# A change to a kernel

A Trainium2 kernel in Tile for eight cores. Each change is traced through the code before it is run; then its result is given, and at the end why.

## The inputs

From the reference program:

~~~python
D_MODEL = 1024
BATCH = 1
SEQ = 512
DEPTH = 1
MLA_HEADS = 8
MLA_NOPE_DIM = 64
MLA_ROPE_DIM = 32
MLA_V_DIM = 64
MLA_Q_RANK = 256
MLA_KV_RANK = 128
MOBA_HEADS = 8
MOBA_HEAD_DIM = 64
MOBA_BLOCK = 256
MOBA_TOPK = 3
MOBA_Q_CHUNK = 32
D_FF = 4 * D_MODEL
ROPE_THETA = 10000.0
NORM_EPS = 1e-6
Q_BLOCK = 128
NEG_INF = -1e30
MLA_WIDTH = MLA_HEADS * MLA_V_DIM
MOBA_WIDTH = MOBA_HEADS * MOBA_HEAD_DIM
MIX_WIDTH = MLA_WIDTH + MOBA_WIDTH
IN_COLS = MLA_Q_RANK + MLA_KV_RANK + MLA_ROPE_DIM + 3 * MOBA_WIDTH
kernel_name = 'hymba_mla_moba_sandwich_layer'
_drawn_inputs = setup_float32
def setup_float32(seed: int = 0) -> dict:
    key = jax.random.key(0)
    ks = jax.random.split(key, 14)
    def nrm(k, shape, scale):
        return jax.random.normal(k, shape, jnp.float32) * scale
    def gain(k, n):
        return 1.0 + 0.05 * jax.random.normal(k, (DEPTH, n), jnp.float32)
    return {
        'x': nrm(ks[0], (BATCH, SEQ, D_MODEL), 1.0),
        'attn_pre_g': gain(ks[1], D_MODEL),
        'w_in': nrm(ks[2], (DEPTH, D_MODEL, IN_COLS), D_MODEL ** -0.5),
        'mla_q_norm_g': gain(ks[3], MLA_Q_RANK),
        'w_mla_q_up': nrm(ks[4], (DEPTH, MLA_Q_RANK, MLA_HEADS * (MLA_NOPE_DIM + MLA_ROPE_DIM)), MLA_Q_RANK ** -0.5),
        'mla_kv_norm_g': gain(ks[5], MLA_KV_RANK),
        'w_mla_kv_up': nrm(ks[6], (DEPTH, MLA_KV_RANK, MLA_HEADS * (MLA_NOPE_DIM + MLA_V_DIM)), MLA_KV_RANK ** -0.5),
        'w_out': nrm(ks[7], (DEPTH, MIX_WIDTH, D_MODEL), MIX_WIDTH ** -0.5),
        'attn_post_g': gain(ks[8], D_MODEL),
        'mlp_pre_g': gain(ks[9], D_MODEL),
        'w_up': nrm(ks[10], (DEPTH, D_MODEL, D_FF), D_MODEL ** -0.5),
        'w_down': nrm(ks[11], (DEPTH, D_FF, D_MODEL), D_FF ** -0.5),
        'mlp_post_g': gain(ks[12], D_MODEL),
    }
def setup_float32(seed=0):
    import zlib
    import numpy as np
    out = dict(_drawn_inputs(seed))
    spreads = {}
    factors = {}
    for name, (base, spread) in spreads.items():
        noise = np.random.default_rng([zlib.crc32(name.encode()), seed]).standard_normal(out[name].shape)
        drawn = base * np.exp(spread * noise) if base else spread * noise
        out[name] = __import__('jax').numpy.asarray(drawn.astype(out[name].dtype))
    for name, factor in factors.items():
        out[name] = (out[name] * factor).astype(out[name].dtype)
    return out
def setup_inputs():
    return {k: jnp.asarray(v).astype(jnp.bfloat16) for k, v in setup_float32(0).items()}
~~~

## The kernel

This version passes the check below. Lines that stand in the diff are not repeated here, as marked.

~~~python
import math
import ml_dtypes
import numpy as np
import concourse.bass as bass
from concourse import mybir
BF = mybir.dt.bfloat16
F32 = mybir.dt.float32
ACT = mybir.ActivationFunctionType
ALU = mybir.AluOpType
AX = mybir.AxisListType
GROUPS = [list(range(8))]
EPS = 1e-6
S, D = 512, 1024
def input_shard_spec():
    eight = ("core_a", "core_b", "hbm")
    return {
        "x": (None, eight, None),
        "w_mla_q_up": (None, None, eight),
        "w_mla_kv_up": (None, None, eight),
        "w_up": (None, None, eight),
        "w_down": (None, eight, None),
    }
def _tables():
    bf = ml_dtypes.bfloat16
    ident = np.eye(128, dtype=np.float32)
    q = np.arange(128)
    mask_n = np.where(q[None, :] <= q[:, None], 0.0, -1e30).astype(np.float32)
    mask_t = mask_n.T.copy()
    rot = np.zeros((128, 128), np.float32)
    for base in (0, 64):
        for i in range(32):
            rot[base + 32 + i, base + i] = -1.0
            rot[base + i, base + 32 + i] = 1.0
    pos = np.arange(S, dtype=np.float32)
    def angles(half):
        inv = (1.0 / (np.float32(10000.0) ** (np.arange(half, dtype=np.float32) / np.float32(half)))).astype(np.float32)
        return pos[:, None] * inv[None, :]
    a64 = angles(32)
    a32 = angles(16)
    p = np.arange(128)
    cosq = np.cos(a64)[:, p % 32].T
    sinq = np.sin(a64)[:, p % 32].T
    tabm = np.concatenate([np.cos(a32)[:, np.arange(32) % 16].T, np.sin(a32)[:, np.arange(32) % 16].T]).astype(bf)
    sel = np.zeros((128, 64), np.float32)
    for k in range(128):
        for h in range(2):
            sel[k, h * 32 + h * 16 + k % 16] = 1.0
    small = np.concatenate([mask_n, mask_t, rot, sel], axis=1).astype(bf)
    rope = np.concatenate([cosq, sinq], axis=1).astype(bf)
    pa = np.arange(128)
    ha, qa, aa = pa // 64, (pa // 16) % 4, pa % 16
# ... lines 52 to 59 stand in the diff
    kr = np.zeros((8, 64, 64), np.float32)
    for r in range(8):
        for t in range(64):
            tok = 64 * r + t
            c, s = np.cos(a32[tok]), np.sin(a32[tok])
            kr[r, t] = np.concatenate([c, c, -s, s])
    return ident.astype(bf), small, rope, tabm, f32, hsel.astype(bf), kr
def kernel(tc, ins, outs):
    nc = tc.nc
    PE, DVE, SC, GP, SP = nc.tensor, nc.vector, nc.scalar, nc.gpsimd, nc.sync
    ET = mybir.EngineType
    out = outs[0][0]
    names = ("ident", "small", "rope", "tabm", "f32", "hsel", "kr")
    ident_d, small_d, rope_d, tabm_d, f32_d, hsel_d, kr_d = (
        nc.inline_tensor(a, name="t_" + n) for n, a in zip(names, _tables())
    )
    def after(inst, earlier):
        tc.add_manual_dep(
            inst.ins,
            earlier.ins.name,
            mybir.DependencyInfo(mybir.DependencyClass.Sync, mybir.DependencyReason.DATA),
            reason="keep the DMA engines free for the exchange",
        )
    with tc.sbuf_pool(name="sb", bufs=1) as sb, tc.psum_pool(name="ps", bufs=8) as ps:
        def T(name, shape, dt=BF):
            return sb.tile(shape, dt, name=name)
        def bank(dt=F32):
            return ps.tile([128, 1024 if dt == BF else 512], dt, name="bank", tag="bank")
        uTo = T("uTo", [128, 8, 64])
        uTg = [T(f"uTg{i}", [128, 8, 4, 64]) for i in range(2)]
        cTo = T("cTo", [128, 4, 64])
        cTg = T("cTg", [128, 8, 4, 64])
# ... lines 92 to 105 stand in the diff
            def exchange(dst, src, **pattern):
                sem = next(sems)
                inc = cc.remote_dma_broadcast_einops(dst, src, remote_sem=sem, **pattern)
                trigger = cc.last_trigger
                cc.wait_inc(sem, inc, acquire=[dst])
# ... lines 111 to 136 stand in the diff
            GP.dma_start(out=g12[10:11, :], in_=ins["mla_kv_norm_g"][0].rearrange("(k p) -> k p", p=128))
            GP.dma_start(out=g12[0:8, :], in_=ins["mlp_pre_g"][0].rearrange("(k p) -> k p", p=128))
            gp2 = T("gp2", [2, 1024])
            GP.dma_start(out=gp2[:, 0:512], in_=ins["attn_post_g"][0].rearrange("(h f) -> h f", h=2))
            GP.dma_start(out=gp2[:, 512:1024], in_=ins["mlp_post_g"][0].rearrange("(h f) -> h f", h=2))
            hsel = T("hsel", [2, 256])
            GP.dma_start(out=hsel[:], in_=hsel_d[:, :])
            epst = T("epst", [128, 1], F32)
            DVE.memset(epst[:], EPS)
            lat = T("lat", [64, 512])
            DVE.memset(lat[:, 384:512], 0.0)
            qT = [T(f"qT{h}", [128, 512]) for h in range(2)]
            kT = [T(f"kT{h}", [128, 512]) for h in range(2)]
            va = [T(f"va{h}", [128, 4, 65]) for h in range(2)]
            dk = [96, 64]
            scale = [96.0**-0.5, 64.0**-0.5]
# ... lines 153 to 179 stand in the diff
                    gT0[:, 4 * i : 4 * i + 4].unsqueeze(2).broadcast_to([128, 4, 64]),
# ... lines 181 to 288 stand in the diff
            lnl = T("lnl", [64, 2], F32)
            SC.activation(lnl[:], ssl[:], ACT.Ln, bias=epst[0:64])
            rl = T("rl", [64, 2], F32)
            SC.activation(rl[:], lnl[:], ACT.Exp, scale=-0.5)
            krr = T("krr", [64, 64], F32)
            DVE.tensor_tensor(krr[:, 0:32], lps[0:64, 384:416], krt[:, 0:32], ALU.mult)
            DVE.tensor_tensor(krr[:, 32:48], lps[0:64, 400:416], krt[:, 32:48], ALU.mult)
# ... lines 296 to 309 stand in the diff
                cTo[:],
                ltp[:, 0:256].rearrange("p (j t) -> p j t", j=4),
                gT1[:, 8:12].unsqueeze(2).broadcast_to([128, 4, 64]),
# ... lines 313 to 318 stand in the diff
                for t in range(2):
# ... lines 320 to 362 stand in the diff
            DVE.tensor_copy(mixT[:].rearrange("p s t -> p (s t)"), xps[:, 0:512])
            sent_m = exchange(mixR[:], mixT[:], rearrange="R p S t -> S p R t")
            wdn = T("wdn", [128, 4, 1024])
            wdn_d = ins["w_down"][0].rearrange("(k p) c -> p k c", p=128)
            for i in range(2):
                d = SP.dma_start(out=wdn[:, 2 * i : 2 * i + 2], in_=wdn_d[:, 2 * i : 2 * i + 2])
                if i == 0:
                    after(d, sent_m)
            gpost = []
            for n in range(2):
                gps = bank()
                PE.matmul(gps[:], hsel[:, 128 * n : 128 * n + 128], gp2[:, 512 * n : 512 * n + 512], start=True, stop=True)
                g = T(f"gpost{n}", [128, 512])
                SC.activation(g[:], gps[:], ACT.Copy)
                gpost.append(g)
            yps = bank()
            for r in range(8):
                for h in range(2):
                    PE.matmul(
                        yps[64 * h : 64 * h + 64, :], mixR[:, r, :], wo[:, r, 512 * h : 512 * h + 512], start=r == 0, stop=r == 7
                    )
            ss1 = T("ss1", [128, 1], F32)
            SC.activation(junk[:, 0:512], yps[:], ACT.Square, accum_out=ss1[:])
            ty = T("ty", [128, 512], F32)
            DVE.tensor_tensor(ty[:], yps[:], gpost[0][:], ALU.mult)
            mps1 = bank()
# ... lines 389 to 451 stand in the diff
                for h in range(2):
                    PE.matmul(
                        fps[lo:hi, :], sel[h], yR[q][:, 512 * h : 512 * h + 512], start=h == 0, stop=h == 1, tile_position=(0, lo)
                    )
                ss = T(f"ssf{q}", [128, 1], F32)
                SC.activation(junk[lo:hi, 0:512], fps[lo:hi, :], ACT.Square, scale=r2b[lo:hi], accum_out=ss[lo:hi])
                t = T(f"tf{q}", [128, 512], F32)
                DVE.scalar_tensor_tensor(t[lo:hi, :], fps[lo:hi, :], r2b[lo:hi], gpost[1][lo:hi, :], ALU.mult, ALU.mult)
                return ss, t
            def finish(q, ss, t):
                lo, hi = 32 * q, 32 * q + 32
                mps = bank()
                PE.matmul(mps[lo:hi, 0:1], pair_b[lo:hi, lo:hi], ss[lo:hi], start=True, stop=True)
                r = rsq(f"f{q}", mps[lo:hi, 0:1], lo, hi)
                DVE.scalar_tensor_tensor(oB[q][lo:hi, :], t[lo:hi, :], r[lo:hi], h1b[lo:hi, :], ALU.mult, ALU.add)
                exchange(oG[q][lo:hi], oB[q][lo:hi, :], repeat="R p f -> S p R f")
# ... lines 468 to 482 stand in the diff
~~~

## The check

Each version is built for the chip and then run in the instruction-level simulator with its race detector on. The run must end, and the outputs must be finite and agree with the reference within bounds. A version can fail by a data race, a semaphore race, a deadlock, NaN or inf, wrong values, a read of memory that it has not written, or a refusal by the build. The simulator fills memory that was never written with NaN and refuses most reads of bytes that still belong to an earlier tile. Tile gives a tile its slot at its first write; tiles of one tag take their slots in the order in which the code first writes them, while other ready work may be reordered; a deadlock over slots is found when the kernel is built.

## Change 1, to the kernel above

~~~diff
--- before.py
+++ after.py
@@ -52,8 +52,8 @@
     qb, hb, ab = pa // 32, (pa // 16) % 2, pa % 16
     pair_a = ((qa[:, None] == qa[None, :]) & (aa[:, None] == aa[None, :])) / 1024.0
     pair_b = ((qb[:, None] == qb[None, :]) & (ab[:, None] == ab[None, :])) / 1024.0
-    perm = (ha[:, None] == hb[None, :]) & (qa[:, None] == qb[None, :]) & (aa[:, None] == ab[None, :])
-    f32 = np.concatenate([pair_a, pair_b, perm], axis=1).astype(np.float32)
+    pair_ab = ((qa[:, None] == qb[None, :]) & (aa[:, None] == ab[None, :])) / 1024.0
+    f32 = np.concatenate([pair_a, pair_b, pair_ab], axis=1).astype(np.float32)
     hsel = np.zeros((2, 256), np.float32)
     hsel[ha, pa] = 1.0
     hsel[hb, 128 + pa] = 1.0
@@ -92,14 +92,14 @@
         mixT = T("mixT", [128, 8, 64])
         mixR = T("mixR", [128, 8, 64])
         u2To = T("u2To", [128, 8, 64])
-        u2Tg = [T(f"u2Tg{i}", [128, 8, 4, 64]) for i in range(2)]
+        u2Tg = [T(f"u2Tg{i}", [128, 8, 2, 64]) for i in range(4)]
         yP = [T(f"yP{i}", [128, 1024]) for i in range(4)]
         yR = [T(f"yR{i}", [128, 1024]) for i in range(4)]
         oB = [T(f"oB{i}", [128, 512]) for i in range(4)]
         oG = [T(f"oG{i}", [128, 8, 512]) for i in range(4)]
-        shared = [uTg[0], uTg[1], cTg, mixR, u2Tg[0], u2Tg[1], *yR, *oG]
+        shared = [uTg[0], uTg[1], cTg, mixR, *u2Tg, *yR, *oG]
         with (
-            tc.collective(replica_groups=GROUPS, shared_outs=[t[:] for t in shared], sems=14) as cc,
+            tc.collective(replica_groups=GROUPS, shared_outs=[t[:] for t in shared], sems=18) as cc,
             tc.manual_schedule(engines={ET.PE, ET.SP}),
         ):
             sems = iter(cc.sems)
@@ -111,26 +111,21 @@
                 return trigger
             xn = T("xn", [64, 1024])
             SP.dma_start(out=xn[:], in_=ins["x"][0])
-            g8 = T("g8", [8, 128])
-            SC.dma_start(out=g8[:], in_=ins["attn_pre_g"][0].rearrange("(k p) -> k p", p=128))
             ident_t = T("ident", [128, 128])
             SC.dma_start(out=ident_t[:], in_=ident_d[:, :])
             ident = ident_t[:]
+            g8 = T("g8", [8, 128])
+            SC.dma_start(out=g8[:], in_=ins["attn_pre_g"][0].rearrange("(k p) -> k p", p=128))
             SC.preload_act_table_set("natural_log_exp_and_others")
-            pid = SP.partition_id()
             w_in = ins["w_in"][0].rearrange("(k p) c -> p k c", p=128)
             wlat = T("wlat", [128, 8, 416])
+            for i in range(2):
+                SP.dma_start(out=wlat[:, 4 * i : 4 * i + 4], in_=w_in[:, 4 * i : 4 * i + 4, 0:416])
+            pid = SP.partition_id()
             wqk = T("wqk", [128, 8, 128])
             wv = T("wv", [128, 8, 64])
             SP.dma_start(out=wqk[:, :, 0:64], in_=w_in[:, :, bass.ds(pid * 64 + 416, 64)])
             SP.dma_start(out=wqk[:, :, 64:128], in_=w_in[:, :, bass.ds(pid * 64 + 928, 64)])
-            small = T("small", [128, 448])
-            SP.dma_start(out=small[:], in_=small_d[:, :])
-            mask_n, mask_t, rotm = (small[:, 128 * i : 128 * i + 128] for i in range(3))
-            sel = [small[:, 384:416], small[:, 416:448]]
-            rope = T("rope", [128, 1024])
-            SP.dma_start(out=rope[:], in_=rope_d[:, :])
-            cosq, sinq = rope[:, 0:512], rope[:, 512:1024]
             g12 = T("g12", [12, 128])
             DVE.memset(g12[:], 1.0)
             GP.dma_start(out=g12[8:10, :], in_=ins["mla_q_norm_g"][0].rearrange("(k p) -> k p", p=128))
@@ -153,27 +148,33 @@
             for h in range(2):
                 DVE.memset(kT[h][dk[h] : dk[h] + 1, :], 1.0)
                 DVE.memset(va[h][:, :, 64:65], 1.0)
-            junk = T("junk", [128, 1024], F32)
-            junk2 = T("junk2", [128, 512], F32)
+            junk = T("junk", [128, 512], F32)
+            junk2 = T("junk2", [64, 512], F32)
             gps0 = bank(BF)
             PE.transpose(gps0[:, 0:8], g8[:], ident[0:8, 0:8])
             gT0 = T("gT0", [128, 8], F32)
             DVE.tensor_copy(gT0[:], gps0[:, 0:8])
-            def rsq(name, ms, lo=0, hi=128, power=-0.5):
+            def rsq(name, ms, lo=0, hi=128, power=-0.5, bias=None):
                 ln = sb.tile([128, 1], F32, name=f"ln_{name}")
-                SC.activation(ln[lo:hi], ms, ACT.Ln, bias=epst[lo:hi])
+                SC.activation(ln[lo:hi], ms, ACT.Ln, bias=epst[lo:hi] if bias is None else bias)
                 r = sb.tile([128, 1], F32, name=f"r_{name}")
                 SC.activation(r[lo:hi], ln[lo:hi], ACT.Exp, scale=power)
                 return r
-            ss0 = T("ss0", [64, 1], F32)
-            SC.activation(junk[0:64, :], xn[:], ACT.Square, scale=1.0 / 32.0, accum_out=ss0[:])
-            r0 = rsq("0", ss0[:], 0, 64)
-            u0 = T("u0", [64, 1024])
+            ss0 = T("ss0", [64, 3], F32)
+            SC.activation(junk[0:64, :], xn[:, 0:512], ACT.Square, scale=1.0 / 32.0, accum_out=ss0[:, 0:1])
+            DVE.scalar_tensor_tensor(
+                junk2[:], xn[:, 512:1024], 1.0 / 1024.0, xn[:, 512:1024], ALU.mult, ALU.mult, accum_out=ss0[:, 1:2]
+            )
+            DVE.tensor_scalar(ss0[:, 2:3], ss0[:, 1:2], EPS, None, ALU.add)
+            r0 = rsq("0", ss0[:, 0:1], 0, 64, bias=ss0[:, 2:3])
+            diag = T("diag", [64, 64])
+            DVE.tensor_scalar(diag[:], ident[0:64, 0:64], r0[0:64], None, ALU.mult)
             for i in range(2):
-                DVE.tensor_scalar(u0[:, 512 * i : 512 * i + 512], xn[:, 512 * i : 512 * i + 512], r0[0:64], None, ALU.mult)
-                tp = bank(BF)
+                tp = bank()
                 for k in range(4):
-                    PE.transpose(tp[:, 64 * k : 64 * k + 64], u0[:, 512 * i + 128 * k : 512 * i + 128 * k + 128], ident[0:64, 0:64])
+                    PE.matmul(
+                        tp[:, 64 * k : 64 * k + 64], xn[:, 512 * i + 128 * k : 512 * i + 128 * k + 128], diag[:], start=True, stop=True
+                    )
                 DVE.tensor_tensor(
                     uTo[:, 4 * i : 4 * i + 4],
                     tp[:, 0:256].rearrange("p (k t) -> p k t", k=4),
@@ -181,108 +182,32 @@
                     ALU.mult,
                 )
                 sent_u = exchange(uTg[i][:], uTo[:, 4 * i : 4 * i + 4], repeat="R p k t -> S p R k t")
-            first = SP.dma_start(out=wv[:], in_=w_in[:, :, bass.ds(pid * 64 + 1440, 64)])
+            krt = T("krt", [64, 64], F32)
+            first = SP.dma_start(out=krt[:], in_=kr_d[bass.ds(pid, 1), :, :])
             after(first, sent_u)
-            for i in range(2):
-                SP.dma_start(out=wlat[:, 4 * i : 4 * i + 4], in_=w_in[:, 4 * i : 4 * i + 4, 0:416])
-            krt = T("krt", [64, 64], F32)
-            SP.dma_start(out=krt[:], in_=kr_d[bass.ds(pid, 1), :, :])
+            SP.dma_start(out=wv[:], in_=w_in[:, :, bass.ds(pid * 64 + 1440, 64)])
+            rope = T("rope", [128, 1024])
+            SP.dma_start(out=rope[:], in_=rope_d[:, :])
+            cosq, sinq = rope[:, 0:512], rope[:, 512:1024]
+            small = T("small", [128, 448])
+            SP.dma_start(out=small[:], in_=small_d[:, :])
+            mask_n, mask_t, rotm = (small[:, 128 * i : 128 * i + 128] for i in range(3))
+            sel = [small[:, 384:416], small[:, 416:448]]
             wqu = T("wqu", [128, 2, 128])
             SP.dma_start(out=wqu[:, :, 0:96], in_=ins["w_mla_q_up"][0].rearrange("(k p) c -> p k c", p=128))
             wkvu = T("wkvu", [128, 128])
             SP.dma_start(out=wkvu[:], in_=ins["w_mla_kv_up"][0])
             tabm = T("tabm", [128, 512])
-            SP.dma_start(out=tabm[64:128, :], in_=tabm_d[:, :])
-            f32c = T("f32c", [128, 384], F32)
-            SP.dma_start(out=f32c[:], in_=f32_d[:, :])
-            pair_a, pair_b, perm = (f32c[:, 128 * i : 128 * i + 128] for i in range(3))
-            xo = T("xo", [128, 512])
-            for h in range(2):
-                SP.dma_start(out=xo[64 * h : 64 * h + 64, :], in_=ins["x"][0][:, 512 * h : 512 * h + 512])
-            qps = bank()
+            SP.dma_start(out=tabm[64:96, :], in_=tabm_d[0:32, :])
+            tabs = T("tabs", [128, 512])
+            SP.dma_start(out=tabs[64:96, :], in_=tabm_d[32:64, :])
+            lps = bank()
             for k in range(8):
-                PE.matmul(qps[:], wqk[:, k, :], uTg[k // 4][:, :, k % 4, :], start=k == 0, stop=k == 7)
-            qraw = T("qraw", [128, 512])
-            SC.activation(qraw[:], qps[:], ACT.Copy)
-            t1 = T("t1", [128, 512])
-            t2 = T("t2", [128, 512])
-            DVE.tensor_tensor(t1[:], qps[:], cosq, ALU.mult)
-            vps = bank()
-            for k in range(8):
-                PE.matmul(vps[0:64, :], wv[:, k, :], uTg[k // 4][:, :, k % 4, :], start=k == 0, stop=k == 7)
-                if k == 2:
-                    rps = bank()
-                    PE.matmul(rps[:], rotm, qraw[:], start=True, stop=True)
-                    DVE.tensor_tensor(t2[:], rps[:], sinq, ALU.mult)
-                    DVE.tensor_tensor(qT[1][0:64, :], t1[0:64, :], t2[0:64, :], ALU.add)
-                    DVE.tensor_tensor(kT[1][0:64, :], t1[64:128, :], t2[64:128, :], ALU.add)
-            def v_tiles(h, src, lo):
-                vT = T(f"vT{h}", [128, 512])
-                SC.activation(vT[lo : lo + 64, :], src, ACT.Copy)
-                def transposes():
-                    vtp = bank(BF)
-                    for q in range(4):
-                        PE.transpose(
-                            vtp[:, 64 * q : 64 * q + 64], vT[lo : lo + 64, 128 * q : 128 * q + 128], ident[lo : lo + 64, lo : lo + 64]
-                        )
-                    DVE.tensor_copy(va[h][:, :, 0:64], vtp[:, 0:256].rearrange("p (q d) -> p q d", q=4))
-                return transposes
-            v1_transposes = v_tiles(1, vps[0:64, :], 0)
-            GP.tensor_scalar(wqu[:, :, 96:112], wqu[:, :, 80:96], -1.0, None, ALU.mult)
-            GP.tensor_copy(wqu[:, :, 112:128], wqu[:, :, 64:80])
-            onat = T("onat", [128, 4, 128])
-            class Head:
-                def __init__(self, h):
-                    self.h, self.K = h, dk[h]
-                    self.nm = T(f"nm{h}", [128, 4])
-                    self.b, self.p = [None] * 4, [None] * 4
-                    self.rec = T(f"rec{h}", [128, 4], F32)
-                    self.ops = None
-                def scores(self, i):
-                    h, K, n = self.h, self.K, 128 * (i + 1)
-                    b = self.b[i] = bank()
-                    PE.matmul(b[:, 0:n], qT[h][0:K, n - 128 : n], kT[h][0:K, 0:n], start=True, stop=False)
-                    PE.matmul(b[:, n - 128 : n], ident, mask_n, start=False, stop=True)
-                    DVE.tensor_reduce(self.nm[:, i : i + 1], b[:, 0:n], AX.X, ALU.max, negate=True)
-                def probs(self, i):
-                    h, K, n, b = self.h, self.K, 128 * (i + 1), self.b[i]
-                    q = slice(n - 128, n)
-                    PE.matmul(b[K : K + 1, 0:128], self.nm[:, i : i + 1], ident, start=True, stop=True)
-                    SC.activation(qT[h][K : K + 1, q], b[K : K + 1, 0:128], ACT.Copy)
-                    for j in range(i + 1):
-                        k = slice(128 * j, 128 * j + 128)
-                        PE.matmul(b[:, k], kT[h][0 : K + 1, k], qT[h][0 : K + 1, q], start=True, stop=j < i)
-                    PE.matmul(b[:, q], ident, mask_t, start=False, stop=True)
-                    p = self.p[i] = T(f"pT{h}{i}", [128, n])
-                    SC.activation(p[:], b[:, 0:n], ACT.Exp, scale=scale[h])
-                def values(self, i):
-                    h = self.h
-                    if self.ops is None:
-                        self.ops = bank()
-                    o = self.ops[:, 65 * i : 65 * i + 65]
-                    for j in range(i + 1):
-                        PE.matmul(o, self.p[i][:, 128 * j : 128 * j + 128], va[h][:, j, :], start=j == 0, stop=j == i)
-                def normalize(self, lo, hi):
-                    h = self.h
-                    ov = self.ops[:, 0:260].rearrange("p (i d) -> p i d", i=4)[:, lo:hi]
-                    DVE.reciprocal(self.rec[:, lo:hi], ov[:, :, 64])
-                    DVE.tensor_tensor(
-                        onat[:, lo:hi, 64 * h : 64 * h + 64],
-                        ov[:, :, 0:64],
-                        self.rec[:, lo:hi].unsqueeze(2).broadcast_to([128, hi - lo, 64]),
-                        ALU.mult,
-                    )
-            moba, mla = Head(1), Head(0)
-            for i in (3, 2, 1, 0):
-                moba.scores(i)
-            v1_transposes()
-            lps = bank()
-            def latents(lo, hi):
-                for k in range(lo, hi):
-                    PE.matmul(lps[0:64, 0:416], uTo[:, k, :], wlat[:, k, :], start=k == 0, stop=k == 7)
-            latents(0, 4)
-            moba.probs(3)
-            latents(4, 8)
+                PE.matmul(lps[0:64, 0:416], uTo[:, k, :], wlat[:, k, :], start=k == 0, stop=k == 7)
+            gps1 = bank(BF)
+            PE.transpose(gps1[:, 0:12], g12[:], ident[0:12, 0:12])
+            gT1 = T("gT1", [128, 12], F32)
+            DVE.tensor_copy(gT1[:], gps1[:, 0:12])
             ssl = T("ssl", [64, 2], F32)
             SC.activation(junk[0:64, 0:256], lps[0:64, 0:256], ACT.Square, scale=1.0 / 16.0, accum_out=ssl[:, 0:1])
             SC.activation(junk[0:64, 0:128], lps[0:64, 256:384], ACT.Square, scale=128.0**-0.5, accum_out=ssl[:, 1:2])
@@ -296,14 +221,13 @@
             DVE.tensor_tensor(krr[:, 48:64], lps[0:64, 384:400], krt[:, 48:64], ALU.mult)
             DVE.tensor_tensor(lat[:, 448:480], krr[:, 0:32], krr[:, 32:64], ALU.add)
             DVE.tensor_scalar(lat[:, 0:256], lps[0:64, 0:256], rl[:, 0:1], None, ALU.mult)
-            DVE.tensor_scalar(lat[:, 256:384], lps[0:64, 256:384], rl[:, 1:2], None, ALU.mult)
-            moba.probs(2)
-            moba.values(3)
+            SC.activation(lat[:, 256:384], lps[0:64, 256:384], ACT.Copy, scale=rl[:, 1:2])
+            qps = bank()
+            def project_qk(lo, hi):
+                for k in range(lo, hi):
+                    PE.matmul(qps[:], wqk[:, k, :], uTg[k // 4][:, :, k % 4, :], start=k == 0, stop=k == 7)
+            project_qk(0, 6)
             ltp = bank(BF)
-            gps1 = bank(BF)
-            PE.transpose(gps1[:, 0:12], g12[:], ident[0:12, 0:12])
-            gT1 = T("gT1", [128, 12], F32)
-            DVE.tensor_copy(gT1[:], gps1[:, 0:12])
             for j in range(4):
                 PE.transpose(ltp[:, 64 * j : 64 * j + 64], lat[:, 128 * j : 128 * j + 128], ident[0:64, 0:64])
             DVE.tensor_tensor(
@@ -313,6 +237,12 @@
                 ALU.mult,
             )
             sent_c = exchange(cTg[:], cTo[:], repeat="R p k t -> S p R k t")
+            project_qk(6, 8)
+            qraw = T("qraw", [128, 512])
+            SC.activation(qraw[:], qps[:], ACT.Copy)
+            t1 = T("t1", [128, 512])
+            t2 = T("t2", [128, 512])
+            DVE.tensor_tensor(t1[:], qps[:], cosq, ALU.mult)
             wo = T("wo", [128, 8, 1024])
             wo_d = ins["w_out"][0].rearrange("(t r p) d -> t p r d", t=2, p=64)
             for i in range(2):
@@ -320,43 +250,151 @@
                     d = SP.dma_start(out=wo[64 * t : 64 * t + 64, 4 * i : 4 * i + 4], in_=wo_d[t, :, 4 * i : 4 * i + 4])
                     if i == t == 0:
                         after(d, sent_c)
+            f32c = T("f32c", [128, 384], F32)
+            SP.dma_start(out=f32c[:], in_=f32_d[:, :])
+            pair_a, pair_b, pair_ab = (f32c[:, 128 * i : 128 * i + 128] for i in range(3))
+            xo = T("xo", [128, 512])
+            for h in range(2):
+                SP.dma_start(out=xo[64 * h : 64 * h + 64, :], in_=ins["x"][0][:, 512 * h : 512 * h + 512])
             wup = T("wup", [128, 8, 512])
             wup_d = ins["w_up"][0].rearrange("(k p) c -> p k c", p=128)
             for i in range(2):
                 SP.dma_start(out=wup[:, 4 * i : 4 * i + 4], in_=wup_d[:, 4 * i : 4 * i + 4])
-            moba.probs(1)
-            moba.values(2)
-            moba.probs(0)
-            moba.values(1)
-            moba.values(0)
-            moba.normalize(0, 4)
+            vps = bank()
+            for k in range(8):
+                for e in range(2):
+                    PE.matmul(
+                        vps[64 * e : 64 * e + 64, 0:256],
+                        wv[:, k, :],
+                        uTg[k // 4][:, 4 * e : 4 * e + 4, k % 4, :],
+                        start=k == 0,
+                        stop=k == 7,
+                    )
+                if k == 4:
+                    rps = bank()
+                    PE.matmul(rps[:], rotm, qraw[:], start=True, stop=True)
+                    DVE.tensor_tensor(t2[:], rps[:], sinq, ALU.mult)
+                    DVE.tensor_tensor(qT[1][0:64, :], t1[0:64, :], t2[0:64, :], ALU.add)
+                    DVE.tensor_tensor(kT[1][0:64, :], t1[64:128, :], t2[64:128, :], ALU.add)
+            vT = T("vT", [128, 256])
+            SC.activation(vT[:], vps[:, 0:256], ACT.Copy)
+            GP.tensor_scalar(wqu[:, :, 96:112], wqu[:, :, 80:96], -1.0, None, ALU.mult)
+            GP.tensor_copy(wqu[:, :, 112:128], wqu[:, :, 64:80])
             mq = bank()
             for k in range(2):
                 PE.matmul(mq[:], wqu[:, k, :], cTg[:, :, k, :], start=k == 0, stop=k == 1)
             mk = bank()
-            PE.matmul(mk[:], wkvu[:], cTg[:, :, 2, :], start=True, stop=True)
+            PE.matmul(mk[0:64, :], wkvu[:, 0:64], cTg[:, :, 2, :], start=True, stop=True)
+            mv = bank()
+            for r in range(8):
+                lo = 64 * (r % 2)
+                PE.matmul(
+                    mv[lo : lo + 64, 64 * (r // 2) : 64 * (r // 2) + 64], cTg[:, r, 2, :], wkvu[:, 64:128], start=True, stop=True
+                )
             m1 = T("m1", [128, 512])
             m2 = T("m2", [128, 512])
+            GP.tensor_copy(kT[0][64:96, :].rearrange("p (r t) -> p r t", r=8), cTg[64:96, :, 3, :])
+            SC.activation(m2[64:96, :], mq[96:128, :], ACT.Copy)
             DVE.tensor_tensor(m1[64:96, :], mq[64:96, :], tabm[64:96, :], ALU.mult)
-            DVE.tensor_tensor(m2[64:96, :], mq[96:128, :], tabm[96:128, :], ALU.mult)
             SC.activation(qT[0][0:64, :], mq[0:64, :], ACT.Copy)
             SC.activation(kT[0][0:64, :], mk[0:64, :], ACT.Copy)
-            GP.tensor_copy(kT[0][64:96, :].rearrange("p (r t) -> p r t", r=8), cTg[64:96, :, 3, :])
+            DVE.tensor_tensor(m2[64:96, :], m2[64:96, :], tabs[64:96, :], ALU.mult)
             DVE.tensor_tensor(qT[0][64:96, :], m1[64:96, :], m2[64:96, :], ALU.add)
-            v0_transposes = v_tiles(0, mk[64:128, :], 64)
-            for i in (3, 2, 1, 0):
-                mla.scores(i)
-            v0_transposes()
-            mla.probs(3)
-            mla.probs(2)
-            mla.values(3)
-            mla.probs(1)
-            mla.values(2)
-            mla.normalize(2, 4)
-            mla.probs(0)
-            mla.values(1)
-            mla.values(0)
-            mla.normalize(0, 2)
+            DVE.tensor_copy(va[0][:, :, 0:64], mv[:, 0:256].rearrange("p (q d) -> p q d", q=4))
+            vtp = bank(BF)
+            for q in range(4):
+                e, c = q // 2, q % 2
+                PE.transpose(
+                    vtp[:, 64 * q : 64 * q + 64],
+                    vT[64 * e : 64 * e + 64, 128 * c : 128 * c + 128],
+                    ident[64 * e : 64 * e + 64, 64 * e : 64 * e + 64],
+                )
+            DVE.tensor_copy(va[1][:, :, 0:64], vtp[:, 0:256].rearrange("p (q d) -> p q d", q=4))
+            onat = T("onat", [128, 4, 128])
+            class Head:
+                def __init__(self, h):
+                    self.h, self.K = h, dk[h]
+                    self.nm = T(f"nm{h}", [128, 4])
+                    self.rec = T(f"rec{h}", [128, 4], F32)
+                    self.o = None
+                    self.nat, self.p = {}, {}
+                def scores(self, tiles):
+                    h, K = self.h, self.K
+                    slots = {3: (0, 0), 2: (1, 0), 0: (1, 384), 1: (2, 0)}
+                    banks = {}
+                    for i in tiles:
+                        b, off = slots[i]
+                        if b not in banks:
+                            banks[b] = bank()
+                        n = 128 * (i + 1)
+                        s_ = banks[b][:, off : off + n]
+                        PE.matmul(s_, qT[h][0:K, n - 128 : n], kT[h][0:K, 0:n], start=True, stop=False)
+                        PE.matmul(s_[:, n - 128 : n], ident, mask_n, start=False, stop=True)
+                        DVE.tensor_reduce(self.nm[:, i : i + 1], s_, AX.X, ALU.max, negate=True)
+                def maxima(self, lo, hi):
+                    h, K = self.h, self.K
+                    b = bank()
+                    for i in range(lo, hi):
+                        PE.matmul(b[K : K + 1, 128 * i : 128 * i + 128], self.nm[:, i : i + 1], ident, start=True, stop=True)
+                    SC.activation(qT[h][K : K + 1, 128 * lo : 128 * hi], b[K : K + 1, 128 * lo : 128 * hi], ACT.Copy)
+                def probs(self, lo, hi):
+                    h, K = self.h, self.K
+                    groups = [[0, 1, 2, 3]] if lo == 3 else [[0, 2], [1]]
+                    for js in groups:
+                        b, off = bank(), 0
+                        for j in js:
+                            first = max(lo, j)
+                            n = 128 * (hi - first)
+                            PE.matmul(
+                                b[:, off : off + n],
+                                kT[h][0 : K + 1, 128 * j : 128 * j + 128],
+                                qT[h][0 : K + 1, 128 * first : 128 * hi],
+                                start=True,
+                                stop=j != first,
+                            )
+                            if j == first:
+                                PE.matmul(b[:, off : off + 128], ident, mask_t, start=False, stop=True)
+                            off += n
+                        p = T(f"p{h}{lo}{js[0]}", [128, off])
+                        SC.activation(p[:], b[:, 0:off], ACT.Exp, scale=scale[h])
+                        off = 0
+                        for j in js:
+                            first = max(lo, j)
+                            for i in range(first, hi):
+                                self.p[i, j] = p[:, off + 128 * (i - first) : off + 128 * (i - first) + 128]
+                            off += 128 * (hi - first)
+                def values(self, lo, hi):
+                    h = self.h
+                    b = bank()
+                    for i in range(lo, hi):
+                        o = b[:, 65 * i : 65 * i + 65]
+                        for j in range(i + 1):
+                            PE.matmul(o, self.p[i, j], va[h][:, j, :], start=j == 0, stop=j == i)
+                    ov = b[:, 0:260].rearrange("p (i d) -> p i d", i=4)[:, lo:hi]
+                    DVE.reciprocal(self.rec[:, lo:hi], ov[:, :, 64])
+                    DVE.tensor_tensor(
+                        onat[:, lo:hi, 64 * h : 64 * h + 64],
+                        ov[:, :, 0:64],
+                        self.rec[:, lo:hi].unsqueeze(2).broadcast_to([128, hi - lo, 64]),
+                        ALU.mult,
+                    )
+            moba, mla = Head(1), Head(0)
+            moba.scores((3,))
+            moba.scores((2, 1, 0))
+            moba.maxima(3, 4)
+            mla.scores((3,))
+            moba.probs(3, 4)
+            moba.maxima(0, 3)
+            mla.scores((2, 1, 0))
+            moba.probs(0, 3)
+            moba.values(3, 4)
+            mla.maxima(3, 4)
+            mla.probs(3, 4)
+            mla.maxima(0, 3)
+            moba.values(0, 3)
+            mla.probs(0, 3)
+            mla.values(3, 4)
+            mla.values(0, 3)
             xps = bank(BF)
             for i in (3, 2, 1, 0):
                 PE.transpose(xps[:, 128 * i : 128 * i + 128], onat[:, i, :], ident)
@@ -389,63 +427,67 @@
             PE.matmul(mps1[:, 0:1], pair_a, ss1[:], start=True, stop=True)
             r1 = rsq("1", mps1[:, 0:1])
             h1c = T("h1c", [128, 512])
-            for j in range(2):
-                c = slice(256 * j, 256 * j + 256)
+            h1 = T("h1", [128, 512], F32)
+            for j in range(4):
+                c = slice(128 * j, 128 * j + 128)
                 DVE.scalar_tensor_tensor(h1c[:, c], ty[:, c], r1[:], xo[:, c], ALU.mult, ALU.add)
-            h1 = T("h1", [128, 512], F32)
-            for i in range(2):
                 tp = bank(BF)
-                for j in (2 * i, 2 * i + 1):
-                    PE.transpose(tp[:, 128 * j : 128 * j + 128], h1c[:, 128 * j : 128 * j + 128], ident)
+                PE.transpose(tp[:, 0:128], h1c[:, c], ident)
                 DVE.tensor_tensor(
-                    u2To[:, 4 * i : 4 * i + 4].rearrange("p (j h) t -> p j h t", h=2),
-                    tp[:, 256 * i : 256 * i + 256].rearrange("p (j h t) -> p j h t", j=2, h=2),
-                    gT1[:, 0:8].rearrange("p (h j) -> p j h", h=2)[:, 2 * i : 2 * i + 2].unsqueeze(3).broadcast_to([128, 2, 2, 64]),
+                    u2To[:, 2 * j : 2 * j + 2],
+                    tp[:, 0:128].rearrange("p (h t) -> p h t", h=2),
+                    gT1[:, 0:8].rearrange("p (h j) -> p j h", h=2)[:, j].unsqueeze(2).broadcast_to([128, 2, 64]),
                     ALU.mult,
                 )
-                exchange(u2Tg[i][:], u2To[:, 4 * i : 4 * i + 4], repeat="R p k t -> S p R k t")
+                exchange(u2Tg[j][:], u2To[:, 2 * j : 2 * j + 2], repeat="R p k t -> S p R k t")
             DVE.scalar_tensor_tensor(h1[:], ty[:], r1[:], xo[:], ALU.mult, ALU.add)
+            h1b = T("h1b", [128, 512], F32)
+            for q in range(4):
+                for h in range(2):
+                    SP.dma_start(
+                        out=h1b[32 * q + 16 * h : 32 * q + 16 * h + 16, :], in_=h1[64 * h + 16 * q : 64 * h + 16 * q + 16, :]
+                    )
             ss2 = T("ss2", [128, 1], F32)
             SC.activation(junk[:, 0:512], h1[:], ACT.Square, accum_out=ss2[:])
+            ups = [bank() for _ in range(4)]
+            def up(j, f):
+                for h in range(2):
+                    PE.matmul(
+                        ups[f][:],
+                        wup[:, 4 * h + j, 128 * f : 128 * f + 128],
+                        u2Tg[j][:, :, h, :].rearrange("p r (q a) -> p q r a", q=4),
+                        start=j == h == 0,
+                        stop=j == 3 and h == 1,
+                    )
+            for j in range(2):
+                for f in range(4):
+                    up(j, f)
             mps2 = bank()
-            PE.matmul(mps2[:, 0:1], pair_a, ss2[:], start=True, stop=True)
-            r2a = rsq("2", mps2[:, 0:1], power=-1.0)
-            hps = bank()
-            PE.matmul(hps[:], perm, h1[:], start=True, stop=True)
-            h1b = T("h1b", [128, 512], F32)
-            SC.activation(h1b[:], hps[:], ACT.Copy)
-            r2ps = bank()
-            PE.matmul(r2ps[:, 0:1], perm, r2a[:], start=True, stop=True)
-            r2b = T("r2b", [128, 1], F32)
-            SC.activation(r2b[:], r2ps[:, 0:1], ACT.Copy)
-            ups = [bank() for _ in range(4)]
-            for i in range(2):
-                for f in range(4):
-                    for kp in range(4):
-                        PE.matmul(
-                            ups[f][:],
-                            wup[:, (kp % 2) * 4 + 2 * i + kp // 2, 128 * f : 128 * f + 128],
-                            u2Tg[i][:, :, kp, :].rearrange("p r (q a) -> p q r a", q=4),
-                            start=i == kp == 0,
-                            stop=i == 1 and kp == 3,
-                        )
+            PE.matmul(mps2[:, 0:1], pair_ab, ss2[:], start=True, stop=True)
+            r2b = rsq("2", mps2[:, 0:1], power=-1.0)
+            for f in range(4):
+                for j in range(2, 4):
+                    up(j, f)
             aT = T("aT", [128, 4, 512])
             for f in range(4):
                 rl_ = T(f"relu{f}", [128, 512], F32)
                 SC.activation(rl_[:], ups[f][:], ACT.Relu)
                 DVE.scalar_tensor_tensor(aT[:, f, :], ups[f][:], 0.0, rl_[:], ALU.max, ALU.mult)
-            def down(q):
-                for h in range(2):
-                    dps = bank()
-                    for f in range(4):
-                        PE.matmul(
-                            dps[:], aT[:, f, 128 * q : 128 * q + 128], wdn[:, f, 512 * h : 512 * h + 512], start=f == 0, stop=f == 3
-                        )
-                    if h == 0:
-                        SC.activation(yP[q][:, 0:512], dps[:], ACT.Copy)
-                    else:
-                        DVE.tensor_copy(yP[q][:, 512:1024], dps[:])
-                exchange(yR[q][:], yP[q][:], rearrange="R (S a) f -> S (R a) f")
+            def down(q, h):
+                dps = bank()
+                for f in range(4):
+                    PE.matmul(
+                        dps[:], aT[:, f, 128 * q : 128 * q + 128], wdn[:, f, 512 * h : 512 * h + 512], start=f == 0, stop=f == 3
+                    )
+                c = slice(512 * h, 512 * h + 512)
+                if h == 0:
+                    SC.activation(yP[q][:, c], dps[:], ACT.Copy)
+                else:
+                    DVE.tensor_copy(yP[q][:, c], dps[:])
+                if q == 3:
+                    exchange(yR[q][:, c], yP[q][:, c], rearrange="R (S a) f -> S (R a) f")
+                elif h == 1:
+                    exchange(yR[q][:], yP[q][:], rearrange="R (S a) f -> S (R a) f")
             def reduce(q):
                 lo, hi = 32 * q, 32 * q + 32
                 fps = bank()
@@ -468,15 +510,15 @@
                 ov = out.rearrange("(r q a) (h f) -> q h a r f", r=8, q=4, h=2)[q]
                 for h in range(2):
                     (SP, SC)[h].dma_start(out=ov[h], in_=oG[q][lo + 16 * h : lo + 16 * h + 16])
-            down(0)
-            down(1)
-            down(2)
-            st0 = reduce(0)
-            down(3)
-            finish(0, *st0)
-            st1 = reduce(1)
-            finish(1, *st1)
-            st2 = reduce(2)
-            finish(2, *st2)
-            st3 = reduce(3)
-            finish(3, *st3)
+            st = {}
+            for q in range(4):
+                for h in range(2):
+                    down(q, h)
+                    if q >= 2:
+                        if h == 0:
+                            st[q - 2] = reduce(q - 2)
+                        else:
+                            finish(q - 2, *st[q - 2])
+            for q in (2, 3):
+                st[q] = reduce(q)
+                finish(q, *st[q])
~~~

### Trace

1. Hunks in order.
- Tables: `perm` becomes `pair_ab`.
- Buffers: `u2Tg` is four tiles [128,8,2,64]; `sems` 14 to 18.
- Loads: `ident` before `g8`; `wlat` early; `small`, `rope`, `krt`, `wv`, `f32c`, `xo` later.
- Norm 0: `junk` [128,512], `junk2` [64,512], `ss0` [64,3], `diag`, fp32 `tp` banks.
- Rope table split into `tabm` and `tabs`.
- Latents before q/k; `lat[:, 256:384]` now by ScalarE.
- V of head 1 in two column halves, V of head 0 as `mv`, both head-1 halves transposed into one `vtp`.
- Attention: `scores`, `maxima`, `probs`, `values` regrouped over the "bank" tag.
- MLP: four u2 exchanges, `h1b` by DMA, `pair_ab`; `down(q, h)`, with `yR[3]` sent in halves.

2. Semaphores. Calls of `exchange`: u 2, c 1, mix 1, u2 4, yR for q 0..2 3, yR[3] 2, oG 4. The sum is 17, drawn by `next(sems)` from 18. The old code used 14 of 14. The iterator does not run out, and each exchange still has its own semaphore. One is unused, and no printed line waits on it.

3. Norm 0. Is the sum complete? ScalarE squares columns 0:512 with scale 1/32 into `ss0[:, 0:1]`. VectorE forms x·x/1024 on 512:1024 into column 1, and adds EPS into column 2. `rsq` takes Ln(column 0 + column 2), on 64 partitions throughout. Both VectorE inputs start at partition 0. `xn` chunk [64,128] as lhsT with `diag` [64,64] gives [128,64] = x transposed times r0. For k=0..3 the columns are 0, 64, 128, 192 of an fp32 bank, each group closed. The values differ only by bf16 rounding of r0.

4. Latents. `lps` reads the local `uTo`, written by both loop trips, and `wlat`, loaded before. `gT1` is now written before its use at 8:12. `ACT.Copy, scale=rl[:, 1:2]` uses a [64,1] fp32 SBUF scale, which ScalarE accepts as a pointer operand. `krt` and `kr_d` are both fp32. `project_qk(0, 6)` then `(6, 8)` is one group in `qps`; the `ltp` transposes between them use another bank.

5. Rope of head 0. `tabs[64:96]` holds table rows 32:64, the sines. ScalarE fills `m2[64:96]` from `mq[96:128]`, then VectorE multiplies in place with both inputs starting at 64. `wkvu[:, 0:64]` gives the nope keys. Correct.

6. `mv`. r=0 writes partitions 0:64, columns 0:64; r=3 writes 64:128, columns 64:128; r=7 writes 64:128, columns 192:256. Token 64r+t lands at tile r//2, partition 64(r%2)+t, as `va[0]` expects. Every matmul contracts 128 rows, so only the column tile changes, and the outputs are in different quadrants. Different column tiles may share a bank.

7. `vps`. Groups e=0 and e=1 interleave over k, both with start at k=0. A `first_mm` clears only the quadrants written, 0-1 against 2-3, so neither destroys the other. Contraction is 128 rows. Closed; `vT[64e+d, t]` holds token 256e+t.

8. `vtp`. The lines are
`PE.transpose(vtp[:, 64 * q : 64 * q + 64], vT[64 * e : 64 * e + 64, 128 * c : 128 * c + 128], ident[64 * e : 64 * e + 64, 64 * e : 64 * e + 64])`.
- q=0: e=0, c=0, contraction rows 0:64, output partitions 0:128, bytes 0:128.
- q=1: e=0, c=1, rows 0:64, bytes 128:256.
- q=2: e=1, c=0, rows 64:128, output partitions 0:128, bytes 256:384.
- q=3: e=1, c=1, rows 64:128, bytes 384:512.

Indices agree with token tile q=2e+c. What orders q=1 and q=2 inside the array? The operands start at partition 0 and then 64, so these are two row tiles of 64 rows, both driving all four quadrants of one bank. The Trainium skill's PSUM page says different row tiles cannot access the same bank at the same time, that software must order them, and that such writes raise the collision error. Start and end in program order do not prevent overlap, since matmuls on different row groups run concurrently. Tile gives two TensorE instructions of one tensor queue order only, which is not enough across row tiles. Nothing else stands between q=1 and q=2: `vT` is ready whole after one activation, and no other engine touches `vtp` until the final copy. Disjoint columns do not help, as the rule is by bank and quadrant.

9. Did the removed code have this pair? `v_tiles(h, src, lo)` kept one `lo` for all four transposes of a bank: 0 for head 1 and 64 for head 0, each in its own `vtp`. The two row tiles per bank are new. Elsewhere, `finish(q)` uses row tile 32q with one bank per q. Step 3's K=64 matmuls all start at row 0. Head 1's scores at K=64 and the 128-row mask matmul both include row 0, so they are not disjoint row tiles.

10. Attention. `scores((2,1,0))`: tile 2 takes columns 0:384 of bank 1, tile 1 a second bank, tile 0 columns 384:512 of bank 1; tile 0's start comes after tile 2's group is finished, and same-bank tracking orders it against the reduce. `probs(3,4)`: four blocks of 128, masked at j=3. `probs(0,3)`: j=0 fills 384 columns, j=2 the last 128, then j=1 fills 256 of another bank. Pairs (0,0),(1,0),(2,0),(2,2),(1,1),(2,1) are all defined before `values(0, 3)`. Tile names such as `p100`, `p101`, `p130` are distinct.

11. Bank slots. `qps` stays open across `ltp` only; `vps` across `rps`; four `ups` plus `mps2` make five. No bank's last reader needs a PE instruction behind a ninth first write, so no slot cycle appears.

12. MLP. u2 tile j carries feature chunks j and 4+j; `wup[:, 4 * h + j]` matches. Start is at j=h=0, stop at j=3, h=1. `pair_ab[k, m]` compares `qa` of k with `qb` of m and sums both h, so `r2b` lands directly in layout b. `h1b` rows 32q+16h+a come from 64h+16q+a, the old permutation. `reduce(0)` runs after `down(2, 0)`, when `yR[0]` has been sent by every core; `reduce(3)` follows both halves of `yR[3]`. No core waits on a send behind its own wait.

13. Weighing. Arithmetic, semaphores, slots and first writes hold. One fault remains, at `vtp`: adjacent PE transposes q=1 and q=2 from row tiles 0 and 64 write one bank with nothing ordering them, on every schedule because PE is in program order. The forecast is a PSUM bank conflict reported as a race; the doubt is whether the detector covers two writes by the same engine.

Verdict before the run: it fails with a data race (chance of passing: 30 in 100).

### Result

The version failed with a data race.

~~~text
concourse.bass_interp.WorkerRaceCondition: Worker process crashed during simulation: 1 (exit code 1), 2 (exit code 1), 4 (exit code 1), 5 (exit code 1), 8 (exit code 1)
Worker 1 raised bass_rust.PsumBankConflict: PSUM bank conflict (core 0): PE WRITE(bank_332) and the earlier PE WRITE(bank_332) both use PSUM bank 6, partitions 0-31, and nothing orders them: the earlier instruction is PE instruction #120 and engine PE is only synchronized with PE instructions through #94. PSUM collision: two Tensor Engine matmuls from different row tiles (stationary operands at SBUF partitions 0 and 64, tiling mode 64x128) write the same PSUM bank quadrant (partitions 0-127 and 0-127) without ordering. The PE array runs different row tiles of one tiling mode concurrently; on t [cut]
Prior Instruction I-334 :  PE Matmult out=[dt.bfloat16@bank_332_set+64:[[1024, 128], [1, 64]]] in=[dt.bfloat16@ident_135_set:[[128, 64], [1, 64]], dt.bfloat16@vT_304_set+128:[[256, 64], [1, 128]]] start_tensor_calc=True stop_tensor_calc=True is_transpose=True tile_size=(64, 128) tile_position=(0, 0) ldweights=False  layer=timed_kernel
Current Instruction I-335 :  PE Matmult out=[dt.bfloat16@bank_332_set+128:[[1024, 128], [1, 64]]] in=[dt.bfloat16@ident_135_set+8256:[[128, 64], [1, 64]], dt.bfloat16@vT_304_set+16384:[[256, 64], [1, 128]]] start_tensor_calc=True stop_tensor_calc=True is_transpose=True tile_size=(64, 128) tile_position=(64, 0) ldweights=False  layer=timed_kernel
Prior Instruction Traceback:
File "kernel.py", line 307, in kernel
PE.transpose(
Current Instruction Traceback:
File "kernel.py", line 307, in kernel
PE.transpose(
E
~~~

## Trying a fix

Step 8 found this fault. I-334 and I-335 are its q=1 and q=2 transposes: byte offsets aside, element starts 64 and 128 of bank_332, `vT` and `ident` from partitions 0 and 64, tiling mode 64x128. A repair must keep each row tile in its own live bank; step 9's search finds no second such pair.

~~~diff
--- before.py
+++ after.py
@@ -302,13 +302,13 @@
             DVE.tensor_tensor(qT[0][64:96, :], m1[64:96, :], m2[64:96, :], ALU.add)
             DVE.tensor_copy(va[0][:, :, 0:64], mv[:, 0:256].rearrange("p (q d) -> p q d", q=4))
-            vtp = bank(BF)
-            for q in range(4):
-                e, c = q // 2, q % 2
-                PE.transpose(
-                    vtp[:, 64 * q : 64 * q + 64],
-                    vT[64 * e : 64 * e + 64, 128 * c : 128 * c + 128],
-                    ident[64 * e : 64 * e + 64, 64 * e : 64 * e + 64],
-                )
-            DVE.tensor_copy(va[1][:, :, 0:64], vtp[:, 0:256].rearrange("p (q d) -> p q d", q=4))
+            for e in range(2):
+                vtp = bank(BF)
+                for c in range(2):
+                    PE.transpose(
+                        vtp[:, 64 * c : 64 * c + 64],
+                        vT[64 * e : 64 * e + 64, 128 * c : 128 * c + 128],
+                        ident[64 * e : 64 * e + 64, 64 * e : 64 * e + 64],
+                    )
+                DVE.tensor_copy(va[1][:, 2 * e : 2 * e + 2, 0:64], vtp[:, 0:128].rearrange("p (c d) -> p c d", c=2))
             onat = T("onat", [128, 4, 128])
             class Head:
~~~

Both transposes of a bank now come from one row tile, and the two live tiles hold different banks. Token tile 2e+c still lands in `va[1]`. The added bank shifts later slots of the eight, but each copy needs only transposes already issued, so no slot cycle follows. The run stopped here, at PE instruction #120, so attention, the MLP and the split `yR[3]` send are untested; that is the main doubt. Chance of passing: 83 in 100.

The patched version passed the check.

The pass confirms that the repaired transposes and the later code build and run clean together; the patched version was not run on a chip. The patch cures the fault, giving up the single `vtp` bank and single copy. "A repair must keep each row tile in its own live bank" is too strong: a wait between the row tiles, or one 128-row tile, would do. "The run stopped here, at PE instruction #120" misreads "the earlier instruction is PE instruction #120": the run stopped at I-335.

## Why change 1 failed

The deciding rule is in the message and on the Trainium skill's PSUM page: row tiles of one tiling mode may not access the same bank quadrant unordered, and queue order alone is not enough. Before the change, `v_tiles` kept one `lo` per bank.

A chip has the same rule: that page reports error 1004 for such writes at four or more fp32 columns, and silently wrong sums at one or two. These bf16 transposes were not run there.

The trace in hindsight. The forecast was right, and step 8 decided it: it ran q=0 to 3 and named the q=1, q=2 pair that the message prints. Step 9 correctly found one `lo` per bank in the removed code. Recounting step 2 gives 2+1+1+4+3+2+4 = 17 of 18 semaphores.

Three sentences of the trace are false, and none touches the fault. Step 1 lists `krt` among the loads that moved later. It moved earlier: it followed `wv` and both halves of `wlat`, and is now the first load after `sent_u`, ahead of `wv`. Step 3 says that the values differ only by bf16 rounding of `r0`. The old code also rounded the product into the bf16 tile `u0`, while the new matmul leaves it in an fp32 bank. Step 12 says that at `reduce(0)` every core has sent `yR[0]`. Program order shows only that this core's own send stands earlier in the code. What makes the read safe is that `acquire=[dst]` holds this core's later reads of `yR[0]` until the announced count has arrived.

Step 11 asserted the absence of a slot cycle without a bank-by-bank table. The patched version builds with one bank tile more, which settles it for that version's order and leaves the failing version's own order to the fact that its build reached the simulator. The result also settles step 13's doubt: the detector does report two PE writes.

To carry over. When a change stacks a transpose's source over two partition halves, list the start partition of each matmul's operands beside its output bank. Two unordered row tiles of one tiling mode writing the same bank and quadrant collide, even at disjoint columns and on one engine.
